# A change to a kernel

A Trainium2 kernel in raw Bass for eight cores. Each change is traced through the code before it is run; then its result is given, and at the end why.

## The inputs

From the reference program:

~~~python
D_MODEL = 1024
BATCH = 8
SEQ = 2048
DEPTH = 2
N_MIXERS = 2
N_RET_LAYERS = (DEPTH + 1) // 2
N_DSA_LAYERS = DEPTH // 2
RET_HEADS = 4
RET_DK = D_MODEL // RET_HEADS
RET_DV = 2 * RET_DK
RET_CHUNK = 128
RET_IN = 2 * RET_HEADS * RET_DK + 2 * RET_HEADS * RET_DV
ATT_HEADS = 8
ATT_DH = D_MODEL // ATT_HEADS
ATT_KV_HEADS = 2
IDX_HEADS = 8
IDX_DH = 64
TOPK_MAX = 256
Q_BLOCK = 64
DSA_IN = (ATT_HEADS * ATT_DH + 2 * ATT_KV_HEADS * ATT_DH
          + IDX_HEADS * IDX_DH + IDX_DH + IDX_HEADS)
D_FF = 4 * D_MODEL
ROPE_THETA = 10000.0
EPS = 1e-6
def setup_inputs(seed: int = 0) -> dict:
    key = jax.random.key(seed)
    ks = jax.random.split(key, 16)
    nrm = lambda k, shape, scale: jax.random.normal(k, shape, jnp.float32) * scale
    gain = lambda k, shape: 1.0 + 0.02 * jax.random.normal(k, shape, jnp.float32)
    x = jax.random.normal(ks[0], (BATCH, SEQ, D_MODEL), jnp.float32)
    positions = jnp.broadcast_to(jnp.arange(SEQ, dtype=jnp.int32), (BATCH, SEQ))
    return {
        "x": x,
        "positions": positions,
        "attn_norm": gain(ks[1], (DEPTH, D_MODEL)),
        "ret_w_in": nrm(ks[2], (N_RET_LAYERS, D_MODEL, RET_IN), D_MODEL ** -0.5),
        "ret_out_norm": gain(ks[3], (N_RET_LAYERS, RET_HEADS, RET_DV)),
        "ret_w_out": nrm(ks[4], (N_RET_LAYERS, RET_HEADS * RET_DV, D_MODEL), (RET_HEADS * RET_DV) ** -0.5),
        "dsa_w_in": nrm(ks[5], (N_DSA_LAYERS, D_MODEL, DSA_IN), D_MODEL ** -0.5),
        "dsa_q_norm": gain(ks[6], (N_DSA_LAYERS, ATT_DH)),
        "dsa_k_norm": gain(ks[7], (N_DSA_LAYERS, ATT_DH)),
        "dsa_kidx_norm": gain(ks[8], (N_DSA_LAYERS, IDX_DH)),
        "dsa_w_out": nrm(ks[9], (N_DSA_LAYERS, ATT_HEADS * ATT_DH, D_MODEL), (ATT_HEADS * ATT_DH) ** -0.5),
        "mlp_norm": gain(ks[10], (DEPTH, D_MODEL)),
        "mlp_w_up": nrm(ks[11], (DEPTH, D_MODEL, D_FF), D_MODEL ** -0.5),
        "mlp_w_down": nrm(ks[12], (DEPTH, D_FF, D_MODEL), D_FF ** -0.5),
    }
~~~

## The kernel

This version passes the check below. Parts that the changes do not touch are left out, as marked.

~~~python
import math
import numpy as np
import concourse.bass as bass
import concourse.mybir as mybir
from concourse.bass_utils import run_bass_kernel_spmd
F32 = mybir.dt.float32
BF16 = mybir.dt.bfloat16
I32 = mybir.dt.int32
ALU = mybir.AluOpType
AF = mybir.ActivationFunctionType
AX = mybir.AxisListType
NCORES = 8
S = 2048
D = 1024
NT = S // 128
KT = D // 128
DFF = 4096
EPS = 1e-6
RH, RDK, RDV = 4, 256, 512
RET_IN = 6144
AH, ADH, AG = 8, 128, 2
IH, IDH = 8, 64
DSA_IN = 2120
TOPK = 256
NBIS = 16
NEG = -30000.0
TWO_PI = 2 * math.pi
FG = 1024
NJ = FG // 128
NG = DFF // FG
NQK = (AH + AG) * ADH
WSC = IH ** -0.5 * IDH ** -0.5
HT = NT // 2
HS = S // 2
RUNS = [(0, 0), (0, 1), (1, 0), (1, 1)]
CH = {0: (0, 512, 4, 128, True), 1: (512, 1024, 4, 128, True), 2: (1024, 1536, 2, 128, True),
      3: (1536, 2048, 8, 64, False), 4: (2048, DSA_IN, 1, 64, True)}
CH_ORDER = [3, 4, 2, 0, 1]
WIN_AT = {3: 0, 2: 1, 0: 0, 1: 1, 4: 2}
HEADS = ["D", "AD", "AP", "AD", "AP", "AD", "DP", "AD"]
WO = 8
NWO = WO + NBIS + 1
CBC = NWO + NBIS + 1
KB = 1024
BASE = 16512
def cost(u):
    kind = u[0]
    if kind == "ix":
        return 0.7 * min(4, u[1] + 1 - 4 * u[2]) / 4
    if kind == "bi":
        return 1.0 + 0.13 * (u[1] + 1)
    return {"up": 1.7, "dn": 1.7, "oT": 1.5, "oM": 3.4, "nT": 0.5, "dt": 1.2, "dP": 1.8, "dR": 0.8, "dT": 0.4,
            "v": 1.7, "g": 1.7, "s": 0.3, "st": 0.6, "o": 1.0, "qk": 1.7, "kt": 0.9, "bp": 4.0, "bf": 3.0, "L": 0.6, "P": 0.6, "ev": 1.5, "op": 2.2}.get(kind, 0.0)
def merge(*streams, lead=1.0):
    streams = [s for s in streams if s]
    total = [sum(cost(u) for u in s) or 1.0 for s in streams]
    total[-1] *= lead
    at, done = [0] * len(streams), [0.0] * len(streams)
    out = []
    while True:
        best = None
        for i, s in enumerate(streams):
            if at[i] < len(s) and (best is None or done[i] * total[best] < done[best] * total[i]):
                best = i
        if best is None:
            return out
        u = streams[best][at[best]]
        out.append(u)
        done[best] += cost(u)
        at[best] += 1
def work_retention():
    def qk(h, tb):
        u = []
        for w in range(2):
            u += [("qk", h, w, tb, 0), ("qk", h, w, tb, 1), ("rope", h, w, tb)]
        return u
    def chunks(h):
        def pre(c):
            return [("v", h, c), ("g", h, c), ("s", h, c), ("st", h, c)]
        u = pre(0)
        for c in range(NT):
            if c + 1 < NT:
                u += pre(c + 1)
            u.append(("o", h, c))
        return u
    def tables(tb):
        return [("rt", tb, f, i) for f in "sc" for i in range(1, 8)]
    out, ready = [("rload",), ("lq", 0), ("lv", 0)], []
    for t in range(NT + 2):
        if t < NT:
            out.append(("n", 0, t))
            out += tables(t // 4)[t % 4 * 4:t % 4 * 4 + 4]
        if t >= 2:
            out.append(("nT", 0, t - 2))
            if (t - 2) % 4 == 3:
                ready += qk(0, (t - 2) // 4) + [("kt", 0, (t - 2) // 4)]
        out += ready[:2]
        ready = ready[2:]
    out += [("lq", 1)] + ready
    for h in range(RH):
        loads = ([("lv", h + 1)] if h + 1 < RH else []) + ([("lq", h + 2)] if h + 2 < RH else [])
        beside = []
        if h + 1 < RH:
            for tb in range(4):
                beside += qk(h + 1, tb) + ([("kt", h + 1, tb - 1)] if tb else [])
            beside.append(("kt", h + 1, 3))
        out += loads + merge(chunks(h), beside)
    return out
def with_norm(units, i, fed):
    out, wait = [], []
    for u in units:
        out.append(u)
        if u in fed:
            out.append(("n", i, fed[u]))
            wait.append(fed[u])
            if len(wait) > 2:
                out.append(("nT", i, wait.pop(0)))
    return out + [("nT", i, t) for t in wait]
def work_ret_out(half):
    tiles = list(range(half * HT, half * HT + HT))
    u = [("oT", tiles[0])]
    for t in tiles:
        if t + 1 in tiles:
            u.append(("oT", t + 1))
        u += [("oM", t, 0), ("oM", t, 1)]
    return with_norm(u, 1, {("oM", t, 1): t for t in tiles})
def work_mlp(l, half):
    run = RUNS.index((l, half))
    out = []
    for g in range(NG):
        G = run * NG + g
        for j in range(NJ):
            for tb in range(2):
                out.append(("up", G, j, tb))
                if g == 0 and run:
                    if j < HT // 2:
                        out.append(("xl", run, 2 * j + tb))
                if (j, tb) == (0, 1) and G:
                    out.append(("lm", G, 3))
                if (j, tb) == (4, 1) and G + 1 < 4 * NG:
                    out.append(("lm", G + 1, 0))
        down = []
        for part in range(2):
            for t in range(HT):
                down.append(("dn", G, part, t))
                if (part, t) == (0, 0) and G + 1 < 4 * NG:
                    down.append(("lm", G + 1, 1))
                if (part, t) == (1, 0) and G + 1 < 4 * NG:
                    down.append(("lm", G + 1, 2))
        if l == 0 and g == NG - 1:
            down = [("lg", 2, half)] + with_norm(down, 2, {("dn", G, 1, t): half * HT + t for t in range(HT)})
        out += down
    return out
def work_tables():
    return [("dtl",)] + [("dt", f, i) for f in ("sa", "ca", "si", "ci") for i in range(8)] + [("dts",)]
def work_project(half):
    tiles = range(half * HT, half * HT + HT)
    units = [(half, c, t) for c in CH_ORDER for t in tiles]
    out = [("tl", half)]
    for i in range(len(units) + 3):
        if i < len(units):
            h, c, t = units[i]
            out.append(("dP",) + units[i])
            if t == half * HT and c in (4, 0):
                out.append(("wl", half, 0 if c == 4 else 1))
        if 1 <= i < len(units) + 1:
            out.append(("dR",) + units[i - 1])
        if i >= 3:
            out.append(("dT",) + units[i - 3])
    return out + [("ld", half)]
def work_attend(half):
    tiles = list(range(half * HT, half * HT + HT))
    def index(qt):
        return [u for kb in range(qt // 4 + 1) for u in [("ix", qt, kb, hi) for hi in range(IH)] + [("ixf", qt, kb)]]
    def select(qt):
        return [("bp", qt)] + ([("bi", qt, k) for k in range(NBIS)] if qt >= 2 else []) + [("bf", qt)]
    def attend(qt):
        pairs = [(g, kt) for g in range(AG) for kt in range(qt + 1)]
        u = []
        for i in range(len(pairs) + 2):
            if i < len(pairs):
                u.append(("L", qt) + pairs[i])
            if i >= 2:
                g, kt = pairs[i - 2]
                u.append(("P", qt, g, kt))
                if kt == qt:
                    u.append(("ev", qt, g))
        return u
    out = []
    for e in tiles[0::2]:
        prepare = index(e) + index(e + 1)
        first, second = select(e), select(e + 1)
        for i in range(max(len(first), len(second)) - 1):
            prepare += first[i:i + 1] * (i < len(first) - 1) + second[i:i + 1] * (i < len(second) - 1)
        before = attend(e - 2) + attend(e - 1) if e - 2 in tiles else []
        out += merge(prepare, before) + [first[-1], second[-1]]
    out += [("xb", tiles[0]), ("xb", tiles[1])] + attend(tiles[-2]) + attend(tiles[-1])
    last = [("lg", 3, half), ("xb", tiles[2])]
    for qt in tiles:
        last += [("xb", qt + 3)] if qt + 3 in tiles else []
        last += [("op", qt, 0), ("op", qt, 1)]
    return out + with_norm(last, 3, {("op", t, 1): t for t in tiles})
PHASES = [
    work_retention(),
    [("lro",)] + [("lm", 0, i) for i in range(4)] + work_ret_out(0),
    merge(work_mlp(0, 0), work_ret_out(1) + work_tables() + [("wl", 0, c) for c in (3, 4, 2)]),
    merge(work_mlp(0, 1), work_project(0) + work_attend(0) + [("wl", 1, c) for c in (3, 4, 2)], lead=1.1),
    merge(work_mlp(1, 0), work_project(1) + work_attend(1)),
    work_mlp(1, 1),
]
ORDER = [u for phase in PHASES for u in phase]
RING_OF = {"v": "chunk", "g": "chunk", "s": "chunk", "st": "chunk", "o": "chunk", "qk": "qk", "oM": "out", "up": "mlp",
           "dn": "mlp", "dP": "dsa", "ix": "dsa", "L": "dsa", "op": "dsa", "pv": "pv", "on": "on", "nT": "tp",
           "kt": "tp", "oT": "tp", "dT": "tp", "bf": "tp"}
RINGS = [
# ... lines 216 to 222 left out
def fillings(u):
    kind = u[0]
    if kind == "st":
        return [u + (i,) for i in range(2)] if u[2] < NT - 1 else []
    if kind == "oT":
        return [u + (0,), u + (1,)]
    if kind == "bf":
        return [u + (k8,) for k8 in range(0, u[1] + 1, 8)]
    if kind == "P":
        return [("pv", u[1], u[2]), ("on", u[1], u[2])] if u[3] == 0 else []
    return [u] if kind in RING_OF else []
def bank_plan():
    bank, before, last = {}, {}, {}
# ... lines 236 to 246 left out
BANK, BEFORE = bank_plan()
def keys(*kinds):
    return [u for u in ORDER if u[0] in kinds]
class Mark:
    def __init__(self, nc, label, names, step=1):
        self.sem = nc.alloc_semaphore(label)
        self.step = step
        self.names = list(names)
        self.value = {name: (i + 1) * step for i, name in enumerate(self.names)}
    def at(self, *name):
        return self.sem, self.value[name[0] if len(name) == 1 else name]
    def up(self):
        return self.sem, self.step
def bc3(ap2d, n):
    return ap2d.unsqueeze(1).to_broadcast([ap2d.shape[0], n, ap2d.shape[1]])
def bc_last(ap2d, m):
    return ap2d.unsqueeze(2).to_broadcast([ap2d.shape[0], ap2d.shape[1], m])
ALL_INPUTS = [("x", [S, D], F32), ("positions", [S], I32), ("attn_norm", [2, D], F32),
# ... lines 265 to 269 left out
def build():
    nc = bass.Bass("TRN2", target_bir_lowering=False)
    dram = {name: nc.dram_tensor(name, shape, dty, kind="ExternalInput").ap() for name, shape, dty in ALL_INPUTS}
    K = {name: nc.dram_tensor(name, list(arr.shape), BF16 if arr.dtype != np.float32 else F32,
                              kind="ExternalInput").ap() for name, arr in consts().items()}
    out = nc.dram_tensor("out", [S, D], F32, kind="ExternalOutput").ap()
    xs0 = nc.dram_tensor("xs0", [S, D], F32, kind="Internal").ap()
    xs1 = nc.dram_tensor("xs1", [S, D], F32, kind="Internal").ap()
    xs2 = nc.dram_tensor("xs2", [S, D], F32, kind="Internal").ap()
    og = nc.dram_tensor("og", [S, RH * RDV], BF16, kind="Internal").ap()
    tabs = {f: nc.dram_tensor("tab_" + f, [128, NT * w], F32, kind="Internal").ap()
            for f, w in (("sa", 64), ("ca", 64), ("si", 32), ("ci", 32))}
    ret_w_in, ret_w_out = dram["ret_w_in"][0], dram["ret_w_out"][0]
    dsa_w_in, dsa_w_out = dram["dsa_w_in"][0], dram["dsa_w_out"][0]
    def rows(ap, t):
        return ap[t * 128:(t + 1) * 128, :]
    def sb(name, at, shape, dtype):
        return nc.alloc_sbuf_tensor_at(name, [128] + shape, dtype, offset=BASE + int(at * KB))
# ... lines 288 to 298 left out
    wall = sb("wall", 2.625, [NT, IH], F32)
    gq = sb("gq", 3.125, [ADH], F32)
    gk = sb("gk", 3.625, [ADH], F32)
    gki = sb("gki", 4.125, [IDH], F32)
    cos = sb("cos", 4.5, [S], F32)
    sin = sb("sin", 12.5, [S], F32)
    kdv = sb("kdv", 20.5, [RH], F32)
    epsq = sb("epsq", 20.75, [RH], F32)
    gain_o = sb("gain_o", 24.5, [RH, RDV], F32)
    maskT = sb("maskT", 32.5, [128], BF16)
    inv = sb("inv", 32.75, [1], F32)
    hT0 = sb("hT0", 33.5, [KT, S], BF16)
    wq = [sb("wq%d" % i, 65.5 + 4 * i, [KT, RDK], BF16) for i in range(2)]
    wk = [sb("wk%d" % i, 73.5 + 4 * i, [KT, RDK], BF16) for i in range(2)]
    wv = [sb("wv%d" % i, 81.5 + 8 * i, [KT, RDV], BF16) for i in range(2)]
    wg = [sb("wg%d" % i, 97.5 + 8 * i, [KT, RDV], BF16) for i in range(2)]
    qT2 = [sb("qT2%d" % i, 113.5 + 8 * i, [2, S], BF16) for i in range(2)]
    kT2 = [sb("kT2%d" % i, 129.5 + 8 * i, [2, S], BF16) for i in range(2)]
    ktm = [sb("ktm%d" % i, 145.5 + 8 * i, [NT, RDK], BF16) for i in range(2)]
    Tst = sb("Tst", 161.5, [2, RDV], F32)
    Sbf = [sb("Sbf%d" % i, 165.5 + 2 * i, [2, RDV], BF16) for i in range(2)]
    tm = [[sb("tm%d%d" % (i, j), 169.5 + 8 * i + 2 * j, [512], F32) for j in range(4)] for i in range(2)]
    vb = [sb("vb%d" % i, 185.5 + i, [RDV], BF16) for i in range(3)]
    sg = [sb("sg%d" % i, 188.5 + 2 * i, [RDV], F32) for i in range(3)]
    sgg = [sb("sgg%d" % i, 194.5 + 2 * i, [RDV], F32) for i in range(3)]
    sTm = [sb("sTm%d" % i, 200.5 + 0.25 * i, [128], BF16) for i in range(3)]
    ogs = [sb("ogs%d" % i, 201.5 + i, [RDV], BF16) for i in range(2)]
    ojunk = sb("ojunk", 203.5, [RDV], BF16)
    posi = sb("posi", 121.5, [S], I32)
    posf = sb("posf", 137.5, [S], F32)
    ra0 = sb("ra0", 153.5, [512], F32)
    rki = sb("rki", 155.5, [512], I32)
    rkf = sb("rkf", 157.5, [512], F32)
    xb0 = [sb("xb0%d" % i, (69.5, 77.5, 89.5)[i], [D], F32) for i in range(3)]
    xacc = sb("xacc", 4.5, [HT, D], F32)
    uT = sb("uT", 36.5, [NJ, HS], BF16)
    wup = [sb("wup%d" % i, 52.5 + 8 * i, [KT, FG // 2], BF16) for i in range(2)]
    wdn = [sb("wdn%d" % i, 68.5 + 8 * i, [NJ, 512], BF16) for i in range(2)]
    rl = [sb("rl%d" % i, 84.5 + 2 * i, [512], F32) for i in range(2)]
    hTh = [[sb("hT%d%d" % (i, half), 88.5 + 16 * half, [KT, HS], BF16) for half in range(2)] for i in range(1, 4)]
    gain = [sb("gain%d" % i, (93.5, 176.5, 180.5, 190.5)[i], [D], F32) for i in range(4)]
    hb = [[sb("hb%d%d" % (i, j), (105.5, 190.5, 184.5, 194.5)[i] + 2 * j, [D], BF16) for j in range((3, 3, 3, 2)[i])]
          for i in range(4)]
    rwo = sb("rwo", 120.5, [2 * KT, D], BF16)
    ogb = [sb("ogb%d" % i, 152.5 + 4 * i, [RH * RDV], BF16) for i in range(2)]
    ogT = [sb("ogT%d" % i, 160.5 + 4 * i, [2 * KT, 128], BF16) for i in range(2)]
    xr = [sb("xr%d" % i, 168.5 + 4 * i, [D], F32) for i in range(2)]
    ft = {f: sb("ft_" + f, at, [NT, w], F32) for f, w, at in (("sa", 64, 120.5), ("ca", 64, 124.5),
                                                              ("si", 32, 128.5), ("ci", 32, 130.5))}
    da0 = sb("da0", 132.5, [NT, 64], F32)
    dki = sb("dki", 136.5, [NT, 64], I32)
    dkf = sb("dkf", 140.5, [NT, 64], F32)
    dposi = sb("dposi", 144.5, [NT], I32)
# ... lines 352 to 364 left out
    rt = [[sb("rt%d%d" % (i, j), 196.5 + 4 * i + j, [256], F32) for j in range(4)] for i in range(2)]
# ... lines 366 to 374 left out
    pf = [nc.alloc_psum_tensor("pf%d" % i, [128, 512], F32) for i in range(8)]
    def pb(fill):
        return pf[BANK[fill]][:].bitcast(BF16)
    def hT(i, t):
        if i == 0:
            return hT0[:, :, t * 128:(t + 1) * 128]
        return hTh[i - 1][t // HT][:, :, t % HT * 128:(t % HT + 1) * 128]
    def mark(label, names, step=1):
        return Mark(nc, label, names, step)
    def slots(label, n, names):
        names = list(names)
        return [Mark(nc, "%s%d" % (label, i), names[i::n], 16) for i in range(n)]
    tiles = range(NT)
    norms = [u[1:] for u in keys("n")]
    x0in = slots("x0in", 3, tiles)
    cin = mark("cin", ["all"], 16 * 9)
    posin = mark("posin", ["all"], 32)
    gin = [mark("gin%d" % i, range(2), 16) for i in range(4)]
    nsq = mark("nsq", norms)
    nre = mark("nre", norms)
    nrs = mark("nrs", norms)
    nhb = mark("nhb", norms)
    fills = [f for u in ORDER for f in fillings(u) if RING_OF[f[0]] == "tp"]
    tpd = mark("tpd", fills)
# ... lines 399 to 407 left out
    ropes = [u[1:] for u in keys("rope")]
    rope_at = {u: i for i, u in enumerate(ropes)}
    ro_a = mark("ro_a", [u + (i,) for u in ropes for i in range(2)])
# ... lines 411 to 421 left out
    o_p = mark("o_p", [u[1:] for u in keys("o")])
# ... lines 423 to 425 left out
    o_g = mark("o_g", [u[1:] for u in keys("o")])
    o_st = slots("o_st", 2, [u[1:] for u in keys("o")])
    rwoin = mark("rwoin", ["all"], 16)
    ogin = slots("ogin", 2, tiles)
# ... lines 430 to 474 left out
    def bis_vector(u):
        qt = u[1]
        if u[0] == "bp":
            if qt < 2:
                return ["diag"]
            return ["min", "diag", "max", "range", "widths"] + (["neg", "start"] if qt % 2 else ["start"])
        if u[0] == "bi":
            return [] if qt % 2 else [(u[2], i) for i in range(3)]
        return (["tau"] if qt >= 2 else []) + ["mask"]
# ... lines 484 to 497 left out
    xbin = slots("xbin", 4, tiles)
    xbst = slots("xbst", 4, tiles)
    emptied = {"v": v_c, "g": g_s, "s": s_m, "st": kv_a, "o": o_g, "qk": qk_s, "oM": om_a, "up": up_r, "dn": dn_a,
               "dP": dp_c, "ix": ix_s, "L": l_e, "op": op_a, "pv": ev_d, "on": ev_d}
    def x_tile(i, t):
        if i == 0:
            return xb0[t % 3][:]
        if i == 3:
            return xb[t % 4][:]
        if i == 1 and t >= HT:
            return xr[t % 2][:]
        return xacc[:, t % HT, :]
    def slot(i, t):
        return t % len(hb[i])
    def ready(u):
        half, c, t = u
        _, _, nh, hd, _ = CH[c]
        f = "a" if hd == 128 else "i"
        m = dp_at[u]
        x3 = raw[m % 3][:, 0:nh * hd].rearrange("p (h d) -> p h d", h=nh)
        to = qkr[m % 2][:, 0:nh * hd].rearrange("p (h d) -> p h d", h=nh)
        return x3, nh, hd // 2, tb_["c" + f][:, t % HT, :], tb_["s" + f][:, t % HT, :], to
    def products(u):
        _, _, nh, hd, _ = CH[u[1]]
        return [r[:, 0:nh * hd // 2].rearrange("p (h d) -> p h d", h=nh) for r in rt[dp_at[u] % 2]]
    def index_keys(qt, kb):
        return kb * 512, min((qt + 1) * 128, (kb + 1) * 512)
    def sync_program(sp):
        for u in ORDER:
            kind = u[0]
            if kind == "rload":
                sp.dma_start(out=posi[:], in_=dram["positions"].partition_broadcast(128)).then_inc(posin.sem, 16)
                sp.dma_start(out=inv[:], in_=K["inv128"]).then_inc(posin.sem, 16)
                sp.dma_start(out=gain[0][:], in_=dram["attn_norm"][0].partition_broadcast(128)).then_inc(gin[0].sem, 16)
                sp.dma_start(out=ident[:], in_=K["ident"]).then_inc(cin.sem, 16)
                sp.dma_start(out=kdv[:], in_=K["kdv"]).then_inc(cin.sem, 16)
                sp.dma_start(out=epsq[:], in_=K["epsq"]).then_inc(cin.sem, 16)
                sp.dma_start(out=maskT[:], in_=K["maskT"]).then_inc(cin.sem, 16)
                sp.dma_start(out=gain_o[:], in_=dram["ret_out_norm"][0].rearrange("h d -> (h d)").partition_broadcast(
                    128)).then_inc(cin.sem, 16)
                sp.dma_start(out=negm[:], in_=K["negm"]).then_inc(cin.sem, 16)
                sp.dma_start(out=pw2[:], in_=K["pw2"].partition_broadcast(128)).then_inc(cin.sem, 16)
                sp.dma_start(out=gk[:], in_=dram["dsa_k_norm"][0].partition_broadcast(128)).then_inc(cin.sem, 16)
                sp.dma_start(out=gki[:], in_=dram["dsa_kidx_norm"][0].partition_broadcast(128)).then_inc(cin.sem, 16)
                sp.dma_start(out=gq[:], in_=dram["dsa_q_norm"][0].partition_broadcast(128)).then_inc(*gqin.up())
            elif kind == "n" and u[1] == 0:
                t = u[2]
                if t >= 3:
                    sp.wait_ge(*nhb.at(0, t - 3))
                sp.dma_start(out=xb0[t % 3][:], in_=rows(dram["x"], t)).then_inc(*x0in[t % 3].up())
            elif kind == "o":
                _, h, c = u
                sp.wait_ge(*o_g.at(h, c))
                sp.dma_start(out=og[c * 128:(c + 1) * 128, h * RDV:(h + 1) * RDV], in_=ogs[c % 2][:]).then_inc(
                    *o_st[c % 2].up())
            elif kind == "lro":
                sp.wait_ge(*o_g.at(RH - 1, NT - 1))
                sp.wait_ge(*o_st[0].at(RH - 1, NT - 2))
                sp.wait_ge(*o_st[1].at(RH - 1, NT - 1))
                sp.dma_start(out=gain[1][:], in_=dram["mlp_norm"][0].partition_broadcast(128)).then_inc(gin[1].sem, 16)
            elif kind == "oT":
                t = u[1]
                if t >= 2:
                    sp.wait_ge(*tpd.at("oT", t - 2, 1))
                    sp.wait_ge(*xain[t % 2].at(t - 2))
                sp.dma_start(out=ogb[t % 2][:], in_=rows(og, t)).then_inc(*ogin[t % 2].up())
                if t < HT:
                    sp.dma_start(out=xacc[:, t, :], in_=rows(dram["x"], t)).then_inc(*xain[t % 2].up())
                else:
                    if t >= HT + 2:
                        sp.wait_ge(*nhb.at(1, t - 2))
                        sp.wait_ge(*xrst[t % 2].at(t - 2))
                    sp.dma_start(out=xr[t % 2][:], in_=rows(dram["x"], t)).then_inc(*xain[t % 2].up())
            elif kind == "oM" and u[1] >= HT and u[2] == 1:
                t = u[1]
                sp.wait_ge(*om_a.at(t, 1))
                sp.dma_start(out=rows(xs0, t), in_=xr[t % 2][:]).then_inc(*xrst[t % 2].up())
            elif kind == "dtl":
                sp.wait_ge(*om_p.at(NT - 1, 1))
                with nc.allow_non_contiguous_dma(reason="positions by tile"):
                    sp.dma_start(out=dposi[:], in_=dram["positions"].rearrange("(t p) -> p t", p=128)).then_inc(
                        dtin.sem, 16)
                sp.dma_start(out=inva[:], in_=K["inv64"].partition_broadcast(128)).then_inc(dtin.sem, 16)
                sp.dma_start(out=invi[:], in_=K["inv32"].partition_broadcast(128)).then_inc(dtin.sem, 16)
            elif kind == "dts":
                for f in ("sa", "ca", "si", "ci"):
                    sp.wait_ge(*dtrig.at(f))
                    sp.dma_start(out=tabs[f], in_=ft[f][:].rearrange("p t d -> p (t d)")).then_inc(dtst.sem, 16)
            elif kind == "lg":
                _, i, half = u
                if i == 2:
                    if half:
                        sp.wait_ge(*tpd.at("bf", HT - 1, 0))
                    sp.dma_start(out=gain[2][:], in_=dram["attn_norm"][1].partition_broadcast(128)).then_inc(
                        gin[2].sem, 16)
                else:
                    sp.wait_ge(*l_p.at(half * HT + HT - 1, 1, half * HT + HT - 1))
                    sp.dma_start(out=gain[3][:], in_=dram["mlp_norm"][1].partition_broadcast(128)).then_inc(
                        gin[3].sem, 16)
            elif kind == "xl":
                _, run, tl = u
                l, half = RUNS[run]
                if tl % 4 == 0:
                    sp.wait_ge(*xst[tl // 4].at(run - 1))
                    if run < 3:
                        sp.wait_ge(*nhb.at(2, RUNS[run - 1][1] * HT + tl + 3))
                t = half * HT + tl
                if l == 0:
                    sp.wait_ge(*xrst[t % 2].at(t))
                else:
                    sp.wait_ge(*xbst[t % 4].at(t))
                sp.dma_start(out=xacc[:, tl, :], in_=rows((xs0, xs2)[l], t)).then_inc(xin[tl // 4].sem, 16)
            elif kind == "dn" and u[1] % NG == NG - 1 and u[2] == 1:
                _, G, _, tl = u
                l, half = RUNS[G // NG]
                sp.wait_ge(*dn_a.at(G, 1, tl))
                sp.dma_start(out=rows((xs1, out)[l], half * HT + tl), in_=xacc[:, tl, :]).then_inc(xst[tl // 4].sem, 16)
            elif kind == "tl":
                half = u[1]
                if half == 0:
                    sp.wait_ge(*dtst.at("all"))
                sp.wait_ge(*nhb.at(2, half * HT + HT - 1))
                sp.wait_ge(*tpd.at("nT", 2, half * HT + HT - 1))
                for f in ("ca", "sa", "ci", "si"):
                    w = HT * (64 if f[1] == "a" else 32)
                    sp.dma_start(out=tb_[f][:].rearrange("p t d -> p (t d)"),
                                 in_=tabs[f][:, half * w:(half + 1) * w]).then_inc(tbin.sem, 16)
            elif kind == "xb":
                qt = u[1]
# ... lines 627 to 645 left out
    def tensor_program(pe):
        def fresh(f):
            if BEFORE[f] is not None:
                kind = BEFORE[f][0]
                if RING_OF[kind] == "tp":
                    pe.wait_ge(*tev.at(*BEFORE[f]))
                else:
                    m = ix_c if kind == "ix" and HEADS[BEFORE[f][3]] == "AP" else emptied[kind]
                    pe.wait_ge(*m.at(*BEFORE[f][1:]))
            return pf[BANK[f]][:].bitcast(BF16) if RING_OF[f[0]] == "tp" else pf[BANK[f]]
        def block_ready(i, t0):
            pe.wait_ge(tev.sem, max(tev.value["nT", i, t] for t in range(t0, t0 + 4)))
        for u in ORDER:
# ... lines 659 to 789 left out
            elif kind == "dT":
# ... lines 791 to 795 left out
                for i in range({0: 4, 1: 4, 2: 2, 3: 4, 4: 1}[c]):
                    ins = pe.transpose(out=to[:, i * 128:(i + 1) * 128],
                                       in_=qkr[dp_at[u[1:]] % 2][:, i * 128:(i + 1) * 128], identity=ident[:])
                ins.then_inc(*tpd.up())
            elif kind == "ix":
                _, qt, kb, hi = u
                k0, k1 = index_keys(qt, kb)
                po = 64 * (hi % 2)
                if (qt % HT, kb, hi) == (0, 0, 0):
                    pe.wait_ge(tev.sem, max(tev.value[f] for f in fills if f[0] == "dT" and f[1] == qt // HT))
                pe.matmul(out=fresh(u)[:, 0:k1 - k0], lhsT=qiT[po:po + 64, hi // 2, qt % HT * 128:(qt % HT + 1) * 128],
                          rhs=kiT[po:po + 64, k0:k1], start=True, stop=True).then_inc(*ix_p.up())
            elif kind == "bf":
                qt = u[1]
                pe.wait_ge(*b_d.at(qt, "mask"))
                for k8 in range(0, qt + 1, 8):
                    to = fresh(u + (k8,))
                    for j in range(min(8, qt + 1 - k8)):
                        ins = pe.transpose(out=to[:, j * 128:(j + 1) * 128],
                                           in_=nmask[qt % 2][:, (k8 + j) * 128:(k8 + j + 1) * 128], identity=ident[:])
                    ins.then_inc(*tpd.up())
            elif kind == "L":
                _, qt, g, kt = u
                pe.wait_ge(*tev.at("bf", qt, kt // 8 * 8))
                bank = fresh(u)
                pe.matmul(out=bank[:], lhsT=kT[:, g, kt * 128:(kt + 1) * 128],
                          rhs=qT[:, qt % HT, 4 * g:4 * g + 4, :].rearrange("p h q -> p (h q)"), start=True, stop=False)
                pe.matmul(out=bank[:].rearrange("p (h q) -> p h q", h=4), lhsT=ident[:],
                          rhs=bc3(nmT[qt % 2][:, kt, :], 4), start=False, stop=True).then_inc(*l_p.up())
            elif kind == "P":
                _, qt, g, kt = u
                n = pair_at[u[1:]]
                pe.wait_ge(*l_e.at(qt, g, kt))
                if kt == 0:
                    pv, on = fresh(("pv", qt, g)), fresh(("on", qt, g))
                pe.matmul(out=pv[:], lhsT=vtm[:, kt, g * ADH:(g + 1) * ADH], rhs=ebuf[n % 3][:], start=(kt == 0),
                          stop=(kt == qt))
                pe.matmul(out=on[:], lhsT=ones[:], rhs=ebuf[n % 3][:], start=(kt == 0),
                          stop=(kt == qt)).then_inc(*p_p.up())
            elif kind == "op":
                _, qt, half = u
# ... lines 837 to 844 left out
    def scalar_program(act):
        ups = {u[1:]: i for i, u in enumerate(keys("up"))}
        up_list = [u[1:] for u in keys("up")]
        for u in ORDER:
            kind = u[0]
            if kind == "rt" and u[3] == 7:
                _, tb, f, _ = u
                sl = slice(tb * 512, (tb + 1) * 512)
                act.wait_ge(*rtab.at(tb, f, 7))
                act.activation(out=(sin if f == "s" else cos)[:, sl], in_=ra0[:], func=AF.Sin).then_inc(*rtrig.up())
            elif kind == "n":
                _, i, t = u
                if i == 0:
                    act.wait_ge(*x0in[t % 3].at(t))
                elif i == 1:
                    act.wait_ge(*om_a.at(t, 1))
                elif i == 2:
                    act.wait_ge(*dn_a.at((t // HT) * NG + NG - 1, 1, t % HT))
                    if t == HT:
                        act.wait_ge(*tpd.at("bf", HT - 1, 0))
                        act.wait_ge(*l_p.at(HT - 1, 1, HT - 1))
                else:
# ... lines 867 to 871 left out
                if t >= n:
                    act.wait_ge(*tpd.at("nT", i, t - n))
                if t >= 3:
                    act.wait_ge(*nhb.at(i, t - 3))
                act.activation(out=hb[i][slot(i, t)][:], in_=x_tile(i, t), func=AF.Square, scale=1.0 / 32.0,
                               accum_out=nst[i][t % 3][:, 0:1]).then_inc(*nsq.up())
            elif kind == "nT":
                _, i, t = u
                act.wait_ge(*tpd.at(*u))
                if i == 2 and t % HT == 0:
                    act.wait_ge(*up_p.at((t // HT) * NG + NG - 1, NJ - 1, 1))
                if i == 3 and t % HT == 0:
                    act.wait_ge(*b_d.at(t + HT - 1, "mask"))
                act.copy(out=hT(i, t), in_=pb(u).rearrange("p (k n) -> p k n", k=KT)).then_inc(*tev.up())
            elif kind == "kt":
                _, h, c4 = u
                act.wait_ge(*tpd.at(*u))
                if h >= 2 and c4 == 0:
                    act.wait_ge(*kv_p.at(h - 2, NT - 2, 1))
                act.copy(out=ktm[h % 2][:, c4 * 4:(c4 + 1) * 4, :],
                         in_=pb(u).rearrange("p (c d) -> p c d", c=4)).then_inc(*tev.up())
            elif kind == "v":
# ... lines 894 to 896 left out
                if n >= 3:
                    act.wait_ge(*o_p.at((n - 3) // NT, (n - 3) % NT))
                if n == 0:
                    act.wait_ge(*cin.at("all"))
                act.activation(out=vb[n % 3][:], in_=pf[BANK[u]][:], func=AF.Copy, scale=kdv[:, h:h + 1]).then_inc(
                    *v_c.up())
            elif kind == "g":
# ... lines 904 to 906 left out
                if n >= 3:
                    act.wait_ge(*g_g.at((n - 3) // NT, (n - 3) % NT))
                act.activation(out=sg[n % 3][:], in_=pf[BANK[u]][:], func=AF.Silu).then_inc(*g_s.up())
            elif kind == "st" and u[2] > 0:
                _, h, c = u
                cd = (1.0 - 2.0 ** (-5.0 - h)) ** 128
                if c >= 2:
                    act.wait_ge(*o_p.at(h, c - 2))
                for dti in range(2):
                    act.wait_ge(*kv_a.at(h, c - 1, dti))
# ... lines 917 to 1056 left out
    def vector_program(dve):
# ... lines 1058 to 1076 left out
        for u in ORDER:
# ... lines 1078 to 1106 left out
            elif kind == "rope":
# ... lines 1108 to 1110 left out
                A, B = pf[BANK["qk", h, w, tb, 0]], pf[BANK["qk", h, w, tb, 1]]
# ... lines 1112 to 1312 left out
    def gpsimd_program(pool):
# ... lines 1314 to 1319 left out
        for u in ORDER:
            kind = u[0]
            if kind == "n":
                _, i, t = u
                st = nst[i][t % 3]
                pool.wait_ge(*nsq.at(i, t))
                pool.tensor_scalar(out=st[:, 1:2], in0=st[:, 0:1], scalar1=EPS, scalar2=None, op0=ALU.add).then_inc(
                    *nre.up())
                pool.wait_ge(*nre.at(i, t))
                pool.tensor_tensor(out=st[:, 2:3], in0=st[:, 1:2], in1=mhalf[:, 0:1], op=ALU.pow).then_inc(*nrs.up())
            elif kind in ("lq", "lv"):
                h, first = u[1], 0 if kind == "lq" else 2
                if h == 1:
                    pool.wait_ge(*nhb.at(0, NT - 1))
                if h >= 2:
                    pool.wait_ge(*(qk_p.at(h - 2, 1, 3, 1) if kind == "lq" else o_p.at(h - 2, NT - 1)))
                for w, (to, c0, wd) in enumerate(((wq, h * RDK, RDK), (wk, 1024 + h * RDK, RDK),
                                                  (wv, 2048 + h * RDV, RDV), (wg, 4096 + h * RDV, RDV))):
                    if w // 2 * 2 == first:
                        pool.dma_start(out=to[h % 2][:], in_=ret_w_in[:, c0:c0 + wd].rearrange(
                            "(k p) f -> p k f", p=128)).then_inc(*lwin[w][h % 2].up())
            elif kind == "rope":
# ... lines 1342 to 1344 left out
                if h >= 2:
                    pool.wait_ge(*o_p.at(h - 2, NT - 1))
                pool.tensor_tensor(out=to[:, 0, sl], in0=t[0][:], in1=t[1][:], op=ALU.subtract).then_inc(*ro_a.up())
                pool.tensor_tensor(out=to[:, 1, sl], in0=t[2][:], in1=t[3][:], op=ALU.add).then_inc(*ro_a.up())
            elif kind == "g":
                _, h, c = u
                n = h * NT + c
                pool.wait_ge(*g_s.at(h, c))
                if n >= 3:
                    pool.wait_ge(*o_g.at((n - 3) // NT, (n - 3) % NT))
                pool.tensor_tensor(out=sgg[n % 3][:], in0=sg[n % 3][:], in1=gain_o[:, h, :], op=ALU.mult).then_inc(
                    *g_g.up())
            elif kind == "st" and u[2] == 0:
                h = u[1]
                if h:
                    pool.wait_ge(*t_b.at(h - 1, NT - 1))
                pool.memset(Tst[:], 0.0).then_inc(*t_z.up())
            elif kind == "o":
                _, h, c = u
                st = ost[c % 2]
                pool.wait_ge(*o_q.at(h, c))
                pool.tensor_scalar(out=st[:, 1:2], in0=st[:, 0:1], scalar1=epsq[:, h:h + 1], scalar2=None,
                                   op0=ALU.add).then_inc(*o_e.up())
                pool.wait_ge(*o_e.at(h, c))
                pool.tensor_tensor(out=st[:, 2:3], in0=st[:, 1:2], in1=mhalf[:, 0:1], op=ALU.pow).then_inc(*o_r.up())
            elif kind == "lro":
                pool.wait_ge(*o_g.at(RH - 1, NT - 1))
                pool.dma_start(out=rwo[:], in_=ret_w_out.rearrange("(j p) n -> p j n", p=128)).then_inc(*rwoin.up())
            elif kind == "lm":
                _, G, part = u
                l, g = RUNS[G // NG][0], G % NG
                if part < 2:
                    if G:
                        pool.wait_ge(*up_p.at(G - 1, 4 * part + 3, 1))
                    c0 = g * FG + part * FG // 2
                    pool.dma_start(out=wup[part][:], in_=dram["mlp_w_up"][l][:, c0:c0 + FG // 2].rearrange(
                        "(k p) f -> p k f", p=128)).then_inc(*wupin[part].up())
                else:
# ... lines 1383 to 1397 left out
            elif kind == "wl":
# ... lines 1399 to 1401 left out
                elif half == 0:
                    pool.wait_ge(*nhb.at(1, NT - 1))
                    pool.wait_ge(*xrst[0].at(NT - 2))
                    pool.wait_ge(*xrst[1].at(NT - 1))
# ... lines 1406 to 1416 left out
            elif kind == "dR":
# ... lines 1418 to 1424 left out
                if m >= 2:
                    pool.wait_ge(*rp_p.at(*dps[m - 2], 5))
                    pool.wait_ge(*tpd.at("dT", *dps[m - 2]))
                pool.tensor_tensor(out=tv[0], in0=x1, in1=cb, op=ALU.mult).then_inc(*rp_p.up())
                pool.tensor_tensor(out=tv[1], in0=x2, in1=sb_, op=ALU.mult).then_inc(*rp_p.up())
# ... lines 1430 to 1473 left out
_CONSTS = None
def consts():
    global _CONSTS
    if _CONSTS is None:
# ... lines 1478 to 1491 left out
        _CONSTS = c
# ... lines 1493 to 1512 left out
~~~

## The check

Each version is built for the chip and then run in the instruction-level simulator with its race detector on. The run must end, and the outputs must be finite and agree with the reference within bounds. A version can fail by a data race, a semaphore race, a deadlock, NaN or inf, wrong values, a read of memory that it has not written, or a refusal by the build. The simulator fills memory that was never written with NaN and refuses most reads of bytes that still belong to an earlier tile. The race detector takes semaphore waits and drains, with what follows from them, as order. Queue order serves between TensorE's matmuls and transposes, except in the row-tile case below; on another engine it does not order a compute instruction's write after an earlier compute instruction's read, whatever the distance. It also counts as data races, when nothing orders them, two engines on one PSUM bank and 32-partition quadrant, reads included; two matmuls from different row tiles of one tiling mode into one bank and quadrant; and two Pool instructions in which different Q7 cores both read or both write the same 16 partitions, the cores being counted from each operand's start partition. A wait on an engine's compute instruction covers its earlier compute instructions. Most reads of SBUF or PSUM bytes last written under another tensor's name are refused, padding included.

## Change 1, to the kernel above

~~~diff
--- before.py
+++ after.py
@@ -51,9 +51,11 @@
         return 1.0 + 0.13 * (u[1] + 1)
     return {"up": 1.7, "dn": 1.7, "oT": 1.5, "oM": 3.4, "nT": 0.5, "dt": 1.2, "dP": 1.8, "dR": 0.8, "dT": 0.4,
             "v": 1.7, "g": 1.7, "s": 0.3, "st": 0.6, "o": 1.0, "qk": 1.7, "kt": 0.9, "bp": 4.0, "bf": 3.0, "L": 0.6, "P": 0.6, "ev": 1.5, "op": 2.2}.get(kind, 0.0)
-def merge(*streams, lead=1.0):
+def startup(u):
+    return {"n": 2.0, "rt": 0.2}.get(u[0], cost(u))
+def merge(*streams, lead=1.0, price=cost):
     streams = [s for s in streams if s]
-    total = [sum(cost(u) for u in s) or 1.0 for s in streams]
+    total = [sum(price(u) for u in s) or 1.0 for s in streams]
     total[-1] *= lead
     at, done = [0] * len(streams), [0.0] * len(streams)
     out = []
@@ -66,7 +68,7 @@
             return out
         u = streams[best][at[best]]
         out.append(u)
-        done[best] += cost(u)
+        done[best] += price(u)
         at[best] += 1
 def work_retention():
     def qk(h, tb):
@@ -74,37 +76,54 @@
         for w in range(2):
             u += [("qk", h, w, tb, 0), ("qk", h, w, tb, 1), ("rope", h, w, tb)]
         return u
-    def chunks(h):
-        def pre(c):
-            return [("v", h, c), ("g", h, c), ("s", h, c), ("st", h, c)]
-        u = pre(0)
-        for c in range(NT):
-            if c + 1 < NT:
-                u += pre(c + 1)
-            u.append(("o", h, c))
+    def chunks():
+        def pre(n):
+            h, c = divmod(n, NT)
+            u = [("v", h, c), ("g", h, c), ("s", h, c), ("st", h, c)]
+            if c == 2 and 1 <= h < RH - 1:
+                u.append(("lv", h + 1))
+            if (h, c) == (RH - 1, 2):
+                u.append(("lrw",))
+            if (h, c) == (RH - 1, 10):
+                u += [("lro",), ("og", 0), ("xo", 0), ("og", 1), ("xo", 1)]
+            return u
+        u = [[] for _ in range(4 * RH)]
+        for n in range(NT * RH):
+            if n == 0:
+                u[0] += pre(0)
+            if n + 1 < NT * RH:
+                u[n // 4] += pre(n + 1)
+            u[n // 4].append(("o",) + divmod(n, NT))
         return u
     def tables(tb):
         return [("rt", tb, f, i) for f in "sc" for i in range(1, 8)]
-    out, ready = [("rload",), ("lq", 0), ("lv", 0)], []
-    for t in range(NT + 2):
-        if t < NT:
-            out.append(("n", 0, t))
-            out += tables(t // 4)[t % 4 * 4:t % 4 * 4 + 4]
-        if t >= 2:
-            out.append(("nT", 0, t - 2))
-            if (t - 2) % 4 == 3:
-                ready += qk(0, (t - 2) // 4) + [("kt", 0, (t - 2) // 4)]
-        out += ready[:2]
-        ready = ready[2:]
-    out += [("lq", 1)] + ready
-    for h in range(RH):
-        loads = ([("lv", h + 1)] if h + 1 < RH else []) + ([("lq", h + 2)] if h + 2 < RH else [])
-        beside = []
-        if h + 1 < RH:
-            for tb in range(4):
-                beside += qk(h + 1, tb) + ([("kt", h + 1, tb - 1)] if tb else [])
-            beside.append(("kt", h + 1, 3))
-        out += loads + merge(chunks(h), beside)
+    out = [("rload",)]
+    norm = {t: [("n", 0, t)] + tables(t // 4)[t % 4 * 4:t % 4 * 4 + 4] for t in range(NT)}
+    for t in range(6):
+        out += norm[t] + {1: [("lq", 0)], 3: [("lv", 0)]}.get(t, []) + ([("nT", 0, t - 2)] if t >= 2 else [])
+    steps = [(h, tb) for h in range(RH) for tb in range(4)]
+    chunk = chunks()
+    made = 0
+    def make(upto):
+        nonlocal made
+        u = []
+        while made < min(upto, len(steps)):
+            h, tb = steps[made]
+            u += qk(h, tb)
+            if tb == 3 and h + 2 < RH:
+                u.append(("lq", h + 2))
+            u.append(("kt", h, tb))
+            made += 1
+        return u
+    for s in range(-1, len(steps)):
+        rest = []
+        for t in range(4 * s + 10, min(4 * s + 14, NT + 2)):
+            if s < 3:
+                rest += (norm[t] if t < NT else []) + [("nT", 0, t - 2)]
+        if s == 2:
+            rest += [("lq", 1), ("lv", 1)]
+        work = chunk[s] if s >= 0 else []
+        out += merge(work, make(s + (2 if s < 3 else 3)), rest, price=startup if s < 3 else cost)
     return out
 def with_norm(units, i, fed):
     out, wait = [], []
@@ -122,6 +141,12 @@
     for t in tiles:
         if t + 1 in tiles:
             u.append(("oT", t + 1))
+        if t + 2 < NT:
+            u.append(("og", t + 2))
+        if t + 1 in tiles and t >= HT + 1:
+            u.append(("xo", t + 1))
+        if t + 2 < HT + 2:
+            u.append(("xo", t + 2))
         u += [("oM", t, 0), ("oM", t, 1)]
     return with_norm(u, 1, {("oM", t, 1): t for t in tiles})
 def work_mlp(l, half):
@@ -202,7 +227,7 @@
     return out + with_norm(last, 3, {("op", t, 1): t for t in tiles})
 PHASES = [
     work_retention(),
-    [("lro",)] + [("lm", 0, i) for i in range(4)] + work_ret_out(0),
+    [("lm", 0, i) for i in range(4)] + work_ret_out(0),
     merge(work_mlp(0, 0), work_ret_out(1) + work_tables() + [("wl", 0, c) for c in (3, 4, 2)]),
     merge(work_mlp(0, 1), work_project(0) + work_attend(0) + [("wl", 1, c) for c in (3, 4, 2)], lead=1.1),
     merge(work_mlp(1, 0), work_project(1) + work_attend(1)),
@@ -302,47 +327,47 @@
     gki = sb("gki", 4.125, [IDH], F32)
     cos = sb("cos", 4.5, [S], F32)
     sin = sb("sin", 12.5, [S], F32)
-    kdv = sb("kdv", 20.5, [RH], F32)
-    epsq = sb("epsq", 20.75, [RH], F32)
+    kdv = sb("kdv", 4.4375, [RH], F32)
+    epsq = sb("epsq", 4.46875, [RH], F32)
     gain_o = sb("gain_o", 24.5, [RH, RDV], F32)
     maskT = sb("maskT", 32.5, [128], BF16)
     inv = sb("inv", 32.75, [1], F32)
     hT0 = sb("hT0", 33.5, [KT, S], BF16)
     wq = [sb("wq%d" % i, 65.5 + 4 * i, [KT, RDK], BF16) for i in range(2)]
     wk = [sb("wk%d" % i, 73.5 + 4 * i, [KT, RDK], BF16) for i in range(2)]
-    wv = [sb("wv%d" % i, 81.5 + 8 * i, [KT, RDV], BF16) for i in range(2)]
+    wv = [sb("wv%d" % i, (144.5, 89.5)[i], [KT, RDV], BF16) for i in range(2)]
     wg = [sb("wg%d" % i, 97.5 + 8 * i, [KT, RDV], BF16) for i in range(2)]
-    qT2 = [sb("qT2%d" % i, 113.5 + 8 * i, [2, S], BF16) for i in range(2)]
-    kT2 = [sb("kT2%d" % i, 129.5 + 8 * i, [2, S], BF16) for i in range(2)]
-    ktm = [sb("ktm%d" % i, 145.5 + 8 * i, [NT, RDK], BF16) for i in range(2)]
-    Tst = sb("Tst", 161.5, [2, RDV], F32)
-    Sbf = [sb("Sbf%d" % i, 165.5 + 2 * i, [2, RDV], BF16) for i in range(2)]
-    tm = [[sb("tm%d%d" % (i, j), 169.5 + 8 * i + 2 * j, [512], F32) for j in range(4)] for i in range(2)]
-    vb = [sb("vb%d" % i, 185.5 + i, [RDV], BF16) for i in range(3)]
-    sg = [sb("sg%d" % i, 188.5 + 2 * i, [RDV], F32) for i in range(3)]
-    sgg = [sb("sgg%d" % i, 194.5 + 2 * i, [RDV], F32) for i in range(3)]
-    sTm = [sb("sTm%d" % i, 200.5 + 0.25 * i, [128], BF16) for i in range(3)]
-    ogs = [sb("ogs%d" % i, 201.5 + i, [RDV], BF16) for i in range(2)]
-    ojunk = sb("ojunk", 203.5, [RDV], BF16)
-    posi = sb("posi", 121.5, [S], I32)
-    posf = sb("posf", 137.5, [S], F32)
-    ra0 = sb("ra0", 153.5, [512], F32)
-    rki = sb("rki", 155.5, [512], I32)
-    rkf = sb("rkf", 157.5, [512], F32)
-    xb0 = [sb("xb0%d" % i, (69.5, 77.5, 89.5)[i], [D], F32) for i in range(3)]
+    qT2 = [sb("qT2%d" % i, (120.5, 81.5)[i], [2, S], BF16) for i in range(2)]
+    kT2 = [sb("kT2%d" % i, (128.5, 152.5)[i], [2, S], BF16) for i in range(2)]
+    ktm = [sb("ktm%d" % i, (136.5, 196.5)[i], [NT, RDK], BF16) for i in range(2)]
+    Tst = sb("Tst", 160.5, [2, RDV], F32)
+    Sbf = [sb("Sbf%d" % i, 164.5 + 2 * i, [2, RDV], BF16) for i in range(2)]
+    tm = [[sb("tm%d%d" % (i, j), 168.5 + 8 * i + 2 * j, [512], F32) for j in range(4)] for i in range(2)]
+    vb = [sb("vb%d" % i, 113.5 + i, [RDV], BF16) for i in range(3)]
+    sg = [sb("sg%d" % i, 184.5 + 2 * i, [RDV], F32) for i in range(3)]
+    sgg = [sb("sgg%d" % i, 190.5 + 2 * i, [RDV], F32) for i in range(3)]
+    sTm = [sb("sTm%d" % i, 119.5 + 0.25 * i, [128], BF16) for i in range(3)]
+    ogs = [sb("ogs%d" % i, 116.5 + i, [RDV], BF16) for i in range(2)]
+    ojunk = sb("ojunk", 118.5, [RDV], BF16)
+    posi = sb("posi", 81.5, [S], I32)
+    posf = sb("posf", 152.5, [S], F32)
+    ra0 = sb("ra0", 196.5, [512], F32)
+    rki = sb("rki", 198.5, [512], I32)
+    rkf = sb("rkf", 200.5, [512], F32)
+    xb0 = [sb("xb0%d" % i, (69.5, 77.5, 89.5, 93.5)[i], [D], F32) for i in range(4)]
     xacc = sb("xacc", 4.5, [HT, D], F32)
     uT = sb("uT", 36.5, [NJ, HS], BF16)
     wup = [sb("wup%d" % i, 52.5 + 8 * i, [KT, FG // 2], BF16) for i in range(2)]
     wdn = [sb("wdn%d" % i, 68.5 + 8 * i, [NJ, 512], BF16) for i in range(2)]
     rl = [sb("rl%d" % i, 84.5 + 2 * i, [512], F32) for i in range(2)]
     hTh = [[sb("hT%d%d" % (i, half), 88.5 + 16 * half, [KT, HS], BF16) for half in range(2)] for i in range(1, 4)]
-    gain = [sb("gain%d" % i, (93.5, 176.5, 180.5, 190.5)[i], [D], F32) for i in range(4)]
+    gain = [sb("gain%d" % i, (20.5, 176.5, 180.5, 190.5)[i], [D], F32) for i in range(4)]
     hb = [[sb("hb%d%d" % (i, j), (105.5, 190.5, 184.5, 194.5)[i] + 2 * j, [D], BF16) for j in range((3, 3, 3, 2)[i])]
           for i in range(4)]
     rwo = sb("rwo", 120.5, [2 * KT, D], BF16)
-    ogb = [sb("ogb%d" % i, 152.5 + 4 * i, [RH * RDV], BF16) for i in range(2)]
+    ogb = [sb("ogb%d" % i, 168.5 + 4 * i, [RH * RDV], BF16) for i in range(2)]
     ogT = [sb("ogT%d" % i, 160.5 + 4 * i, [2 * KT, 128], BF16) for i in range(2)]
-    xr = [sb("xr%d" % i, 168.5 + 4 * i, [D], F32) for i in range(2)]
+    xr = [sb("xr%d" % i, 152.5 + 4 * i, [D], F32) for i in range(2)]
     ft = {f: sb("ft_" + f, at, [NT, w], F32) for f, w, at in (("sa", 64, 120.5), ("ca", 64, 124.5),
                                                               ("si", 32, 128.5), ("ci", 32, 130.5))}
     da0 = sb("da0", 132.5, [NT, 64], F32)
@@ -386,7 +411,7 @@
         return [Mark(nc, "%s%d" % (label, i), names[i::n], 16) for i in range(n)]
     tiles = range(NT)
     norms = [u[1:] for u in keys("n")]
-    x0in = slots("x0in", 3, tiles)
+    x0in = slots("x0in", 4, tiles)
     cin = mark("cin", ["all"], 16 * 9)
     posin = mark("posin", ["all"], 32)
     gin = [mark("gin%d" % i, range(2), 16) for i in range(4)]
@@ -501,7 +526,7 @@
                "dP": dp_c, "ix": ix_s, "L": l_e, "op": op_a, "pv": ev_d, "on": ev_d}
     def x_tile(i, t):
         if i == 0:
-            return xb0[t % 3][:]
+            return xb0[t % 4][:]
         if i == 3:
             return xb[t % 4][:]
         if i == 1 and t >= HT:
@@ -526,9 +551,11 @@
         for u in ORDER:
             kind = u[0]
             if kind == "rload":
+                for t in range(3):
+                    sp.dma_start(out=xb0[t][:], in_=rows(dram["x"], t)).then_inc(*x0in[t].up())
+                sp.dma_start(out=gain[0][:], in_=dram["attn_norm"][0].partition_broadcast(128)).then_inc(gin[0].sem, 16)
                 sp.dma_start(out=posi[:], in_=dram["positions"].partition_broadcast(128)).then_inc(posin.sem, 16)
                 sp.dma_start(out=inv[:], in_=K["inv128"]).then_inc(posin.sem, 16)
-                sp.dma_start(out=gain[0][:], in_=dram["attn_norm"][0].partition_broadcast(128)).then_inc(gin[0].sem, 16)
                 sp.dma_start(out=ident[:], in_=K["ident"]).then_inc(cin.sem, 16)
                 sp.dma_start(out=kdv[:], in_=K["kdv"]).then_inc(cin.sem, 16)
                 sp.dma_start(out=epsq[:], in_=K["epsq"]).then_inc(cin.sem, 16)
@@ -541,26 +568,30 @@
                 sp.dma_start(out=gki[:], in_=dram["dsa_kidx_norm"][0].partition_broadcast(128)).then_inc(cin.sem, 16)
                 sp.dma_start(out=gq[:], in_=dram["dsa_q_norm"][0].partition_broadcast(128)).then_inc(*gqin.up())
             elif kind == "n" and u[1] == 0:
-                t = u[2]
-                if t >= 3:
-                    sp.wait_ge(*nhb.at(0, t - 3))
-                sp.dma_start(out=xb0[t % 3][:], in_=rows(dram["x"], t)).then_inc(*x0in[t % 3].up())
+                t = u[2] + 3
+                if t < NT:
+                    if t >= 4:
+                        sp.wait_ge(*nhb.at(0, t - 4))
+                    sp.dma_start(out=xb0[t % 4][:], in_=rows(dram["x"], t)).then_inc(*x0in[t % 4].up())
             elif kind == "o":
                 _, h, c = u
                 sp.wait_ge(*o_g.at(h, c))
                 sp.dma_start(out=og[c * 128:(c + 1) * 128, h * RDV:(h + 1) * RDV], in_=ogs[c % 2][:]).then_inc(
                     *o_st[c % 2].up())
             elif kind == "lro":
-                sp.wait_ge(*o_g.at(RH - 1, NT - 1))
-                sp.wait_ge(*o_st[0].at(RH - 1, NT - 2))
-                sp.wait_ge(*o_st[1].at(RH - 1, NT - 1))
+                sp.wait_ge(*ro_a.at(*ropes[-1], 1))
                 sp.dma_start(out=gain[1][:], in_=dram["mlp_norm"][0].partition_broadcast(128)).then_inc(gin[1].sem, 16)
-            elif kind == "oT":
+            elif kind == "og":
+                t = u[1]
+                sp.wait_ge(*o_st[t % 2].at(RH - 1, t))
+                if t >= 2:
+                    sp.wait_ge(*tpd.at("oT", t - 2, 1))
+                sp.dma_start(out=ogb[t % 2][:], in_=rows(og, t)).then_inc(*ogin[t % 2].up())
+            elif kind == "xo":
                 t = u[1]
                 if t >= 2:
-                    sp.wait_ge(*tpd.at("oT", t - 2, 1))
                     sp.wait_ge(*xain[t % 2].at(t - 2))
-                sp.dma_start(out=ogb[t % 2][:], in_=rows(og, t)).then_inc(*ogin[t % 2].up())
+                    sp.wait_ge(*o_g.at(RH - 1, NT - 1))
                 if t < HT:
                     sp.dma_start(out=xacc[:, t, :], in_=rows(dram["x"], t)).then_inc(*xain[t % 2].up())
                 else:
@@ -855,7 +886,7 @@
             elif kind == "n":
                 _, i, t = u
                 if i == 0:
-                    act.wait_ge(*x0in[t % 3].at(t))
+                    act.wait_ge(*x0in[t % 4].at(t))
                 elif i == 1:
                     act.wait_ge(*om_a.at(t, 1))
                 elif i == 2:
@@ -1331,6 +1362,7 @@
                 h, first = u[1], 0 if kind == "lq" else 2
                 if h == 1:
                     pool.wait_ge(*nhb.at(0, NT - 1))
+                    pool.wait_ge(*tpd.at("nT", 0, NT - 1))
                 if h >= 2:
                     pool.wait_ge(*(qk_p.at(h - 2, 1, 3, 1) if kind == "lq" else o_p.at(h - 2, NT - 1)))
                 for w, (to, c0, wd) in enumerate(((wq, h * RDK, RDK), (wk, 1024 + h * RDK, RDK),
@@ -1367,12 +1399,14 @@
                                    op0=ALU.add).then_inc(*o_e.up())
                 pool.wait_ge(*o_e.at(h, c))
                 pool.tensor_tensor(out=st[:, 2:3], in0=st[:, 1:2], in1=mhalf[:, 0:1], op=ALU.pow).then_inc(*o_r.up())
-            elif kind == "lro":
-                pool.wait_ge(*o_g.at(RH - 1, NT - 1))
+            elif kind == "lrw":
+                pool.wait_ge(*o_p.at(RH - 2, NT - 1))
                 pool.dma_start(out=rwo[:], in_=ret_w_out.rearrange("(j p) n -> p j n", p=128)).then_inc(*rwoin.up())
             elif kind == "lm":
                 _, G, part = u
                 l, g = RUNS[G // NG][0], G % NG
+                if G == 0:
+                    pool.wait_ge(*o_g.at(RH - 1, NT - 1))
                 if part < 2:
                     if G:
                         pool.wait_ge(*up_p.at(G - 1, 4 * part + 3, 1))
~~~

### Trace

1. Diff, in order.
 - `startup` and `price` alter only the merge order.
 - `work_retention`: chunks are cut into 16 groups and merged with `make(...)` and the norms. `lrw`, `lro`, `og` and `xo` are new or moved units.
 - `work_ret_out`: `og` and `xo` are split out of `oT`.
 - `PHASES`: `lro` leaves phase 1.
 - SBUF map: nearly every retention buffer moves, as do `gain[0]`, `ogb` and `xr`. `xb0` gets four slots.
 - `x0in` gets four semaphores, and `x_tile` uses `t % 4`.
 - SP: x is prefetched three tiles ahead. `lro` loses its `o_g` and both `o_st` waits and gains one on `ro_a`. `og` and `xo` have their own branches.
 - Pool: a `tpd` wait for h == 1, `lrw` on `o_p(2,15)`, and `lm` G == 0 on `o_g(3,15)`.

2. Startup counts. The first loop emits n 0..5 and nT 0..3. s=-1 gives n 6..9, nT 4..7; s=0 gives n 10..13, nT 8..11; s=1 gives n 14,15, nT 12..15; s=2 gives `lq 1`, `lv 1`. All 16 appear once. Step (0,tb) is made at s=tb-1, after its nT tiles and its table slices.

3. Can PE meet `s(0,4)` before its q and k exist, and deadlock? `pre(4)` lies in u[3//4] = u[0], merged with step (0,1).
 - Chunk total 25.5; `s(0,4)` is picked at 23.6/25.5 = 0.925.
 - Make total 7.7; the last rope and kt are picked at 6.8/7.7 = 0.883, so earlier.
 - At s=1 the figures are 19.3/21.2 = 0.910 against 0.883, and s=2 has the same costs.
 - From s=3 two steps are made and the work runs one step further ahead.
 The order holds in every group.

4. x prefetch. Unit n(0,0) loads tile 3 into the free slot 3; n(0,1) loads tile 4 after `nhb.at(0, 0)`; n(0,12) loads tile 15 after nhb(0,11). Each `x0in` semaphore has one DMA in flight. `nhb` follows the ACT square through nsq, nre and nrs, so both readers of the slot are covered.

5. Retention map in KiB: wq 65.5-73.5, wk 73.5-81.5, qT2[1] 81.5-89.5, wv[1] 89.5-97.5, wg 97.5-113.5, vb to 116.5, ogs 116.5-118.5, ojunk to 119.5, sTm to 120.25, qT2[0] 120.5, kT2[0] 128.5, ktm[0] 136.5, wv[0] 144.5-152.5, kT2[1] to 160.5, Tst to 164.5, Sbf to 168.5, tm to 184.5, sg to 190.5, sgg to 196.5, ktm[1] to 204.5. These do not collide. kdv and epsq fit between gki's end at 4.375 and cos at 4.5.
 The temporaries posi, posf and ra0 still sit under qT2[1], kT2[1] and ktm[1]. xb0 lies under wq[1], wk[1] and wv[1], and hb[0] under wg[1]. The h == 1 loads wait for `nhb.at(0, NT - 1)` and `tpd.at("nT", 0, NT - 1)`, which end every use of xb0 and hb[0].

6. Weight loads. `lrw` writes rwo at 120.5-152.5, exactly the even-head qT2, kT2, ktm and wv. It waits for o_p(2,15), and head 3 uses the odd set. PE completes matmuls in order, so earlier v, s, st and kt reads are covered. `lv 2` at (1,2) waits o_p(0,15), and `lv 3` at (2,2) waits o_p(1,15), both earlier in ORDER.

7. `lro` at (3,10) lies in group 57//4 = 14; all ropes are emitted by s=13. The wait on `ro_a.at(*ropes[-1], 1)` ends every Pool read of tm, so gain[1] at 176.5 and ogb at 168.5-176.5 may be written. It also follows the DVE products that read cos, so `xo` 0 and 1 may fill xacc 4.5-12.5. `xo` 2 and later also wait `o_g.at(RH - 1, NT - 1)`, which covers sin, gain_o, maskT and hT0.

8. `og` and `xo` coverage: og 0,1, then 2..9, then 10..15; xo 0,1, then 2..9, then 10..15. xo 10 waits nhb(1,8) and xrst(8), both from units already emitted. No cycle appears. ogT lies over Tst and Sbf; its evacuation follows a PE transpose queued after o(3,15), whose completion closes the Sbf reads. The DVE o code is left out, so its wait on the earlier store of an ogs slot is not printed.

9. The removed `o_st` waits. Formerly SP at `lro` waited for the stores of (3,14) and (3,15), so everything derived from og loads followed the last read of ogs. Who now writes over ogs? It moved from 201.5 to 116.5-118.5. `hTh` for i=1, half 1, starts at 88.5+16 = 104.5 with 2 KiB per k, so k=6 is 116.5-118.5. Tile 8, columns 0:128, writes 116.5-116.75, the start of ogs[0]. The last DMA to read ogs[0] is the store of (3,14).

10. Does a wait put that store before nT(1,8)? `with_norm` emits nT(1,8) after n(1,10), itself after oM(10,1). By then PE has passed oT 11. Its load og 11 waited only `o_st[1].at(RH - 1, 11)`; og 10 waited (3,10). og 14, which waits `o_st[0].at(RH - 1, 14)`, is emitted at t=12 and reaches PE through oT 14 at t=13.
 The printed ACT nT branch has extra waits only for i == 2 and i == 3; for i == 1 it waits `tpd` alone.

11. Other routes. om_a covers o_g(3,15) on DVE, and xo waits it too, but o_g says only that ogs was written; the store is issued after it. The wdn and wup loads hang on o_g likewise. xrst and xain concern other DMAs, and the Trainium skill's DMA page states that completion is not FIFO per issuing engine, so a later load arriving proves nothing about the store. nT(1,9) and nT(1,10) share the gap. nT(1,11) follows oT 14 and is ordered. ogs[1] meets tiles 12..15, and nT(1,12) comes after oT 15, hence after (3,15). The gap is therefore ogs[0] against tiles 8, 9 and 10. The hidden oT and om lines are unchanged, and the old `lro` already made such a wait unnecessary there.

12. Weighing. Startup order, weights and early loads close. What remains is an ACT write over bytes that a store DMA reads, with no semaphore path on any printed line. The store will normally be long finished in time, so values would look right, but a detector that takes only waits as order should report it. The forecast is a data race between ogs[0]'s store of (3,14) and nT(1,8); a hidden wait is the main chance for a pass.

Verdict before the run: it fails with a data race (chance of passing: 17 in 100).

### Result

The version passed the check. It also gave the right result on a Trainium2 chip.

## Why change 1 passed

A near version deadlocked:

~~~text
DeadlockException: Deadlock detected!
simulate(): machine quiescent with 5 timeline(s) still parked — deadlock:
  Core 0: SP waits for an instruction of its own.
  Core 0: SP is stuck at I-459 (EventSemaphore, just before kernel.py:594): xrst0 (Sem155) is 0 and must be >= 16. SP I-462 (DMACopy, kernel.py:598) would add 16, but comes 3 instructions after this wait, on the same engine; 3 more instructions would add to it.
  Core 0: DVE is stuck at I-20772 (EventSemaphore, just before kernel.py:1187): dn_p (Sem166) is 6 and must be >= 7. PE I-4996 (Matmult, kernel.py:798) would add 1, but comes 27 instructions after I-4969, where PE is stuck; 249 more instructions would add to it.
[cut]
~~~

From that version to this one:

~~~diff
--- before.py
+++ after.py
@@ -81,10 +81,10 @@
             h, c = divmod(n, NT)
             u = [("v", h, c), ("g", h, c), ("s", h, c), ("st", h, c)]
-            if c == 0 and 1 <= h < RH - 1:
+            if c == 2 and 1 <= h < RH - 1:
                 u.append(("lv", h + 1))
             if (h, c) == (RH - 1, 2):
                 u.append(("lrw",))
             if (h, c) == (RH - 1, 10):
-                u += [("lro",), ("og", 0), ("og", 1)]
+                u += [("lro",), ("og", 0), ("xo", 0), ("og", 1), ("xo", 1)]
             return u
         u = [[] for _ in range(4 * RH)]
@@ -144,4 +144,8 @@
         if t + 2 < NT:
             u.append(("og", t + 2))
+        if t + 1 in tiles and t >= HT + 1:
+            u.append(("xo", t + 1))
+        if t + 2 < HT + 2:
+            u.append(("xo", t + 2))
         u += [("oM", t, 0), ("oM", t, 1)]
     return with_norm(u, 1, {("oM", t, 1): t for t in tiles})
@@ -583,7 +587,10 @@
                 if t >= 2:
                     sp.wait_ge(*tpd.at("oT", t - 2, 1))
+                sp.dma_start(out=ogb[t % 2][:], in_=rows(og, t)).then_inc(*ogin[t % 2].up())
+            elif kind == "xo":
+                t = u[1]
+                if t >= 2:
                     sp.wait_ge(*xain[t % 2].at(t - 2))
                     sp.wait_ge(*o_g.at(RH - 1, NT - 1))
-                sp.dma_start(out=ogb[t % 2][:], in_=rows(og, t)).then_inc(*ogin[t % 2].up())
                 if t < HT:
                     sp.dma_start(out=xacc[:, t, :], in_=rows(dram["x"], t)).then_inc(*xain[t % 2].up())
~~~

The easiest place to break was SP's refill of `xr`. For t >= HT + 2 it runs `sp.wait_ge(*xrst[t % 2].at(t - 2))`, and SP itself issues the store that meets this wait, at `oM` (t - 2, 1). SP takes its instructions in order, so the refill unit must come later in `ORDER` than that store. This rule comes from the code and the message.

In the near version the refill rode on `og`, which is emitted as `("og", t + 2)` before `oM` of t. Unit `og` 10 therefore waited for tile 8's store before SP had reached it. The message shows this: `xrst0` is 0 and must be >= 16, and the adding DMACopy I-462 comes 3 instructions after the wait I-459 on the same engine. That distance fits the `xr` load, the `om_a` wait and the store. The `nhb` wait in front of it could be met, because norm 8 does not need the store. DVE's wait on `dn_p` is likely a consequence.

Here `xo` is a unit of its own. The line `if t + 1 in tiles and t >= HT + 1:` emits `xo` 10 at t = 9, after `oM` (8, 1) and `n` (1, 8). In the first half `xo` 2 to 9 run two tiles ahead but never take that wait. `og` keeps its early place, since it waits only on `o_st` and `tpd`.

The trace in hindsight. Step 11 is false where it says "a later load arriving proves nothing about the store". The non-FIFO example in the Trainium skill's DMA page is a k = 1 DMA behind a k = 16 one. Here the (3,14) store and the later `og` and `xo` loads each have 128 as slowest dim on both sides, so by that page each uses all 16 engines on SP's queue. The page says a later descriptor's completion guarantees that earlier ones have finished reading, and the hazard was only the store's read of `ogs[0]`. The check's line "A wait on an engine's compute instruction covers its earlier compute instructions" points the same way, though it does not say that it extends to the DMAs of one queue.

SP issues that store before `xo` 10. Tile 10's norm reads `xr`, and ACT runs `act.wait_ge(*om_a.at(t, 1))` for that norm before its copy for nT(1,8), so that write likely follows through `xain` and `om_a`. The consumer's `xain` wait is not printed, and no message shows which order the detector used.

Step 3's "From s=3 two steps are made" is true only at s = 3; s = 4 to 13 make one step each, and its order still holds. The addresses in step 9 hold. Step 8 reached the real risk and closed it correctly, but in one sentence without placing `xo` 10 against `oM` (8, 1).

To carry over. When a load is moved earlier on a queue that also issues the store it waits for, place both units in issue order for the first trip that takes the wait. Before calling a store's SBUF read unordered, check whether a later awaited DMA on the same queue uses the same engines.
